# A change to a kernel

A Trainium2 kernel in raw Bass. Each change is traced through the code before it is run; then its result is given, and at the end why.

## The inputs

From the reference program:

~~~python
D_MODEL = 1024
BATCH = 1
SEQ = 512
DEPTH = 1
CHUNK = 64
N_MEM = 256
HEAD_DIM = 64
D_MIX = D_MODEL
FOX_HEADS = D_MIX // 2 // HEAD_DIM
CHK_HEADS = D_MIX // 2 // HEAD_DIM
D_FOX = FOX_HEADS * HEAD_DIM
D_CHK = CHK_HEADS * HEAD_DIM
LEFT_CHUNKS = 8
BAND = (LEFT_CHUNKS + 1) * CHUNK
MAX_REL = 128
N_REL = 2 * MAX_REL + 1
Q_BLOCK = 128
MEM_HEADS = 4
MEM_HEAD_DIM = D_MODEL // MEM_HEADS
D_FF = 4 * D_MODEL
EPS = 1e-6
D_IN = 3 * D_FOX + FOX_HEADS + 3 * D_CHK
DEPTH_2 = 2
N_MIXERS = 2
CONV_WIDTH = 31
HGRN_HEADS = 8
HGRN_DK = D_MODEL // HGRN_HEADS
HGRN_DV = D_MODEL // HGRN_HEADS
FORGET_DIM = HGRN_HEADS * HGRN_DK
D_FF_2 = 4 * D_MODEL
N_CONV_LAYERS = (DEPTH_2 + 1) // 2
N_HGRN_LAYERS = DEPTH_2 // 2
_drawn_inputs = setup_inputs
def setup_inputs(seed=0):
    out = dict(first_inputs(seed))
    for name, value in second_inputs(seed + 1).items():
        if name != "x":
            out[name + "_2"] = value
    return out
def setup_inputs(seed=0):
    import zlib
    import numpy as np
    out = dict(_drawn_inputs(seed))
    spreads = {}
    factors = {'norm1_g_2': 6.932,
     'norm2_g_2': 3.176,
     'ada_b_2': 4.649,
     'conv_dw_b_2': 25.792,
     'conv_ln_g_2': 8.0,
     'conv_ln_b_2': 45.76,
     'hgrn_lb_logits_2': 8.0,
     'hgrn_gn_g_2': 8.0}
    for name, (base, spread) in spreads.items():
        noise = np.random.default_rng([zlib.crc32(name.encode()), seed]).standard_normal(out[name].shape)
        drawn = base * np.exp(spread * noise) if base else spread * noise
        out[name] = __import__('jax').numpy.asarray(drawn.astype(out[name].dtype))
    for name, factor in factors.items():
        out[name] = (out[name] * factor).astype(out[name].dtype)
    return out
~~~

## The kernel

This version passes the check below. Parts that the changes do not touch are left out, as marked.

~~~python
import itertools
from contextlib import ExitStack
import numpy as np
import concourse.bass as bass
from concourse import mybir
F = mybir.dt.float32
FR = mybir.dt.float32r
U32 = mybir.dt.uint32
ALU = mybir.AluOpType
ACT = mybir.ActivationFunctionType
AX = mybir.AxisListType
ADD, MUL, SUB, MAX, MIN = ALU.add, ALU.mult, ALU.subtract, ALU.max, ALU.min
T = 512
KB = 8
EPS = 1e-6
NEG = -1.0e30
# ... lines 17 to 27 stand in the diff
                  ("ff_pre", 8), ("ff_post", 8), ("n1", 16), ("n2", 16), ("ada_b", 96), ("dw", 8 * TAPS),
                  ("dw_b", 8), ("ln_g", 8), ("ln_b", 8), ("lbl", 16), ("gn", 8), ("final", 8), ("c", 8)]:
# ... lines 30 to 34 left out
class Flag:
    def __init__(self, sem):
        self.sem, self.value, self.of, self.counted = sem, 0, {}, False
    def up(self, *key, by=1):
        self.value += by
        self.of[key] = self.value
        return self.sem, by
    def at(self, *key):
        return self.sem, self.of[key] if self.counted else 0
# ... lines 44 to 46 left out
    def wait_ge(self, sem, value):
        if self.e is not None and self.met.get(id(sem), 0) < value:
            self.met[id(sem)] = value
            self.e.wait_ge(sem, value)
# ... lines 51 to 53 left out
    def wait_ge(self, sem, value):
        return self
class Slots:
    def __init__(self, n):
        self.free = [(i, ()) for i in range(n)]
    def get(self):
        return self.free.pop(0)
    def put(self, i, *events):
        self.free.append((i, events))
def run(gen):
    for _ in gen:
        pass
def weave(main, side, ratio, start=0.0):
    acc = start
    for _ in main:
# ... lines 69 to 73 left out
    for _ in side:
# ... lines 75 to 106 left out
    for i, _ in enumerate(rounds):
# ... lines 108 to 112 left out
    for _ in work:
        pass
def direct(blk):
    return blk in (0, KB - 1)
def conv_first(blk):
    return 15 if blk < KB - 1 else 11
# ... lines 119 to 124 left out
class Schedule:
    def __init__(self):
# ... lines 127 to 133 stand in the diff
    def do(self, kind, **kw):
        kw["kind"] = kind
        self.items.append(kw)
    def take(self, name, k0, c0, nc_, ahead=True, keep=False):
        n = len(self.pieces)
        self.pieces.append((name, k0, c0, nc_))
        self.lows(1 if keep else 99)
        if ahead:
            self.highs(n + NSPLIT)
        if n == 0:
            self.lows()
        return n
# ... lines 146 to 169 left out
    def linear(self, tag, name, k0, c0, ncols, src, ev, width=T, nc_=256, before=None, lag=False, fresh=0, hold=1, keep=False, step=2, ahead=True, between=None):
# ... lines 171 to 220 left out
        scale = norm["scale"](0)
        for half in range(2):
# ... lines 223 to 245 left out
        parts = []
# ... lines 247 to 254 left out
        self.piece_done[n] = parts[-1]["key"]
        for p in parts:
            self.lin.put(p["b"], *ev(tag, p["i"], 0, p["b"], p["key"]))
    def linear_tm(self, tag, name, k0, c0, ncols, src, ev, width=T, keep=False):
# ... lines 259 to 272 left out
    def square(self, tag, j, blk, after, last=False, by="pool", half=None):
        if last:
            s, free = self.tmps.get() if half != 1 else (self.tail[0], ())
            self.tail = (s, ("act", "sq", tag, j))
            self.do("square", tag=tag, j=j, blk=blk, s=s, after=after, free=free, add=None, half=half)
            return
        if self.nsq == 0:
            self.do("square", tag=tag, j=j, blk=blk, s=None, after=after, free=self.acc, add=None, half=None)
            self.acc = (("act", "sq", tag, j),)
        else:
            s, free = self.tmps.get() if half != 1 else (self.part[0], ())
            self.do("square", tag=tag, j=j, blk=blk, s=s, after=after, free=free, add=self.acc, by=by, half=half)
            self.to_add = dict(tag=tag, j=j, s=s, add=self.acc)
            if half == 0:
                self.part = (s, ((by, "acc", tag, j, 0),))
                return
            self.tmps.put(s, (by, "acc", tag, j))
# ... lines 290 to 308 stand in the diff
            self.do("busy", tag=tag, n=busy, b=b, after=after)
            self.lin.put(b, ("mm", "busy", tag))
            self.acc = (("mm", "busy", tag),)
    def close_half(self, tag, size, half, out=None):
        b, after = self.lin.get()
        key, tail = ("mm", "sum", tag), self.tail
        self.do("close", tag=tag, size=size, b=b, after=after, total=self.acc if half else self.part[1], tail=tail, key=key,
                rstd_free=() if half else self.rstd_free, out=out, half=half)
        self.lin.put(b, ("act", "ln", tag) if half else ("act", "ln", tag, 0))
        if half:
# ... lines 319 to 332 stand in the diff
            self.ncol += 1
        self.do("soft_max", us=us, add=add)
# ... lines 335 to 338 left out
    def pair(self, g, p, rows):
        blk, id_ = 4 * g + p, (g, p, rows[-1])
# ... lines 341 to 347 left out
        wait = []
# ... lines 349 to 354 left out
        for units in heads:
            slot, free = self.lslots.get()
# ... lines 357 to 399 left out
    def pairs(self):
# ... lines 401 to 403 left out
        for g in range(2):
            for p in range(4):
# ... lines 406 to 412 left out
                    for h in (2 * p, 2 * p + 1):
                        self.do("rel_mask", h=h, sc=h % 2)
# ... lines 415 to 460 stand in the diff
        for j in range(KB):
            s, free = self.tmps.get()
            self.do("mod", tag=tag, j=j, s=s, half=half,
                    after=(*free, (*self.x_event(before, j), *(end if j >= KB - 2 else ()))))
            if j:
                self.do("mod_lo", tag=tag, j=j - 1, s=held, half=half)
                self.tmps.put(held, ("lo", tag, j - 1, *end))
            held = s
            yield
        self.do("mod_lo", tag=tag, j=KB - 1, s=held, half=half)
        self.tmps.put(held, ("lo", tag, KB - 1, *end))
        if half != 0:
            self.rstd_free = (("dve", "mod", tag, KB - 1),)
# ... lines 474 to 477 left out
        return dict(close=lambda half: self.close_half(tag, 1024, half), scale=lambda half: self.scale(tag, before, half),
                    second=second)
    def ffn(self, tag, w1, r1, w2, r2, src, scaled, ev2, between=None, norm=None):
# ... lines 481 to 499 left out
    def to_x(self, tag, gate, before, last, part=0):
        def ev(t, j, b, half=None):
# ... lines 502 to 508 left out
    def build(self):
        do = self.do
# ... lines 511 to 513 left out
        src = ("h", "mix")
# ... lines 515 to 568 left out
        def rest():
            yield from self.linear("q2", "w_in", 0, 256, 256, src, to_q(2), lag=True)
            yield from self.linear("k2", "w_in", 0, 768, 256, src, to_k(2), lag=True)
            yield from self.linear("q4", "w_in", 0, 1544, 256, src, to_q(4), lag=True)
            yield from self.linear("k4", "w_in", 0, 2056, 256, src, to_k(4), lag=True)
            yield from self.linear_tm("v1", "w_in", 0, 2568, 512, src, to_v(1))
            yield from self.linear("q6", "w_in", 0, 1800, 256, src, to_q(6), lag=True)
            for j in range(4):
                do("mem", j=j)
            yield from mem_squares()
            yield from self.linear("k6", "w_in", 0, 2312, 256, src, to_k(6), lag=True)
            yield from mem_kv()
# ... lines 581 to 586 left out
        def mem_kv():
# ... lines 588 to 595 left out
            def to_mv(t, i, c, b, key):
                do("ev_mv", lin=key, i=i, c=c, b=b)
                return (("act", "mv", i, c),)
# ... lines 599 to 607 stand in the diff
                do("mix_lo", j=j - 1, s=held)
                self.tmps.put(held, ("lo", "y", j - 1))
# ... lines 610 to 612 left out
        self.rstd_free = (("dve", "ynorm", KB - 1),)
        def to_block(tag):
            def ev(t, j, b):
                if j == KB - 1:
                    self.square(tag, j, ("bank", b), (("mm", "lin", t, j),), last=True)
                do("ev_block", tag=tag, lin=t, j=j, b=b)
                if j < KB - 1:
# ... lines 620 to 626 stand in the diff
            self.rstd_free = (("dve", "mq", j),)
            return (("dve", "mq", j),)
        queries = (self.linear("mq", "w_mq", 0, 0, 1024, ("h", "mem_pre"), to_mq,
                        before=lambda: self.close("mem_pre", 1024), fresh=4, hold=5))
# ... lines 631 to 657 left out
        for _ in range(12):
            next(queries)
        outward = self.linear("w_mo", "w_mo", 0, 0, 1024, ("h", "mo"), to_block("mem_post"), fresh=2, step=1)
        for n, _ in enumerate(stagger((munit(h, i) for h in range(4) for i in range(4)), 1)):
# ... lines 662 to 667 left out
        def to_y(q):
            def ev(t, j, b):
                do("ev_y", q=q, lin=t, j=j, b=b)
# ... lines 671 to 676 stand in the diff
            do("cond")
# ... lines 678 to 680 left out
            for ch in range(6):
# ... lines 682 to 693 left out
                do("ada_sum", ch=ch, b=b, after=after)
# ... lines 695 to 702 stand in the diff
        shifts, chain, slots, abank = Slots(2), {}, {}, {}
        def to_a(t, j, b):
            abank[t[1]] = b
            return (("dve", "u", t[1]),)
        def to_u(blk):
            def ev(t, j, b):
                s, free = self.tmps.get()
                do("ev_u", lin=t, b=b, s=s, a=abank[blk], blk=blk, after=free)
                self.tmps.put(s, ("dve", "u", blk))
                return (("act", "sig", blk),)
            return ev
        def taps_dve(blk, ks):
            for k in ks:
                if k == 0:
                    chain[blk] = self.obk.get()
                do("tap", blk=blk, k=k, o=chain[blk][0], after=chain[blk][1] if k == 0 else (), last=k == conv_first(blk) - 1)
                if k == conv_first(blk) - 1:
                    self.obk.put(chain[blk][0], ("dve", "tap", blk, k))
        def taps_pe(blk):
            b, free = self.lin.get()
            do("conv_pe", blk=blk, k0=conv_first(blk), slot=slots[blk], b=b, after=free)
            shifts.put(slots[blk], ("mm", "conv", blk))
            return b
        def conv_sum(blk, b):
            do("conv_sum", blk=blk, b=b, taps=conv_first(blk))
            self.lin.put(b, ("dve", "c", blk))
            if blk < EARLY:
# ... lines 730 to 751 stand in the diff
            mu["s"], free = self.tmps.get()
            do("ln_mean", b=mu["b"], after=after, total=self.acc, s=mu["s"], free=free)
# ... lines 754 to 800 stand in the diff
        do("conv_sum", blk=KB - 1, b=last, taps=conv_first(KB - 1))
        self.lin.put(last, ("dve", "c", KB - 1))
        do("ln_var", j=KB - 2, b=vb, after=(), first=False, last=False)
        db, free = self.lin.get()
# ... lines 805 to 812 left out
        b, after = self.lin.get()
# ... lines 814 to 817 left out
        self.acc = (("mm", "mean"),)
# ... lines 819 to 826 left out
        self.rstd_free = (("dve", "lng", KB - 1),)
# ... lines 828 to 833 left out
        src = ("h", "r1")
# ... lines 835 to 946 left out
        final = []
# ... lines 948 to 964 left out
        for _ in range(12 + lead):
# ... lines 966 to 970 left out
        alongside((next(last) for _ in range(7)), self.paced(beside_scan(KB - 1)), [16 / 7.3 * p for p in pace])
# ... lines 972 to 1011 left out
        rb = {}
# ... lines 1013 to 1024 left out
def build_program(nc, a):
    plan = Schedule()
    with ExitStack() as ctx:
        def sem(name):
            return ctx.enter_context(nc.semaphore(name))
        def sb(stack, name, shape, dt=F):
            return stack.enter_context(nc.sbuf_tensor(name, shape, dt))
# ... lines 1032 to 1044 left out
        s_mm = Flag(sem("s_psum_ready"))
        s_whi, s_wlo, s_wlo_pool = (Flag(sem(f"s_weight_{n}")) for n in ("high", "low", "low_by_pool"))
        s_hi, s_lo = Flag(sem("s_block_high")), Flag(sem("s_block_low"))
        s_act, s_dve, s_pool = Flag(sem("s_act_tile")), Flag(sem("s_dve_tile")), Flag(sem("s_pool_tile"))
        flags = {"mm": s_mm, "act": s_act, "dve": s_dve, "pool": s_pool, "hi": s_hi, "lo": s_lo}
        LANDED = 16
        xT = sb(ctx, "xT", [128, KB, T])
# ... lines 1052 to 1056 left out
        tmp = sb(ctx, "tmp", [128, NTMP, T])
        rstd = sb(ctx, "rstd", [128, T])
        nacc = sb(ctx, "nacc", [128, T])
# ... lines 1060 to 1062 left out
        mod = sb(ctx, "mod", [128, 96])
        modA = sb(ctx, "modA", [128, 32])
        ident, ones = cst[:, 0:128], cst[:, 128:256]
        banks = [ctx.enter_context(nc.psum_tensor(f"bank{i}", [128, T], F)) for i in range(8)]
        def vc(name, j):
            return vec[:, VEC[name] + j:VEC[name] + j + 1]
# ... lines 1069 to 1077 left out
        with ExitStack() as st:
            st.enter_context(nc.sbuf_tensor("keep", [128, 26, T], F))
            mP = sb(st, "mP", [128, 2, 2, T])
        with ExitStack() as st:
            hidH = sb(st, "hidH", [128, KB, T], FR)
# ... lines 1083 to 1088 stand in the diff
            uc = sb(st, "uc", [128, KB, T + 31])
            yc = sb(st, "yc", [128, KB, T])
# ... lines 1091 to 1104 left out
        def view(t, offset, dims, p0=0, parts=None):
            base = t[:]
# ... lines 1107 to 1112 stand in the diff
        mq = [qk[:, j, :] for j in range(8)]
        ymix = [qk[:, 12 + j, :] for j in range(4)] + [vt[:, 1, j, :] for j in range(4)]
        cond = small[:, 200:208]
        lb, lo = small[:, 208:216], small[:, 216:224]
        def block(name, j):
            if name in ("ymix", "bank"):
                return ymix[j] if name == "ymix" else banks[j][:]
# ... lines 1120 to 1126 stand in the diff
            return (hidH, hidL) if src[0] == "hid" else (hH, hL)
        def piece(n):
            name, k0, c0, nc_ = plan.pieces[n]
# ... lines 1130 to 1136 left out
        def first_half(x):
            name, k0, c0, nc_ = plan.pieces[0]
# ... lines 1139 to 1159 left out
        def event(ev):
            if ev[0] == "x":
                return s_x[ev[1]], LANDED
            if ev[0] == "rows":
                return s_rows, LANDED
            return flags[ev[0]].at(*ev[1:])
# ... lines 1166 to 1182 left out
        def tensor_program(pe):
            mm = pe.e.matmul
            for it in plan.items:
                kind = it["kind"]
# ... lines 1187 to 1193 stand in the diff
                    c, end = cols(it["half"]) if it.get("half") is not None else (slice(0, it["width"]), ())
                    ready = end if it.get("split") else ()
# ... lines 1196 to 1242 left out
                elif kind == "close_rows":
# ... lines 1244 to 1246 left out
                    pe.wait_ge(*event(it["tail"][1]))
# ... lines 1248 to 1252 left out
                elif kind == "close" and it["total"] is not None:
# ... lines 1254 to 1258 left out
                    if tail is not None:
                        pe.wait_ge(*event((*tail[1], *end)))
                        m = mm(out[:, c], ones, tmp[:, tail[0], c], start=False, stop=True)
                    m.then_inc(*s_mm.up("sum", it["tag"], *end))
                elif kind == "busy":
# ... lines 1264 to 1273 stand in the diff
                    pe.wait_ge(*s_dve.at("k", blk))
                    for u in it["us"]:
                        pb, i, w, c0 = u["pb"], u["i"], u["w"], u["c0"]
# ... lines 1277 to 1279 left out
                elif kind in ("turn", "mturn"):
                    u = it["u"]
                    pe.wait_ge(*s_dve.at("div", u["id"]))
                    c0 = u.get("c0", 0)
# ... lines 1284 to 1430 left out
        def scalar_program(act):
# ... lines 1432 to 1442 left out
            for it in plan.items:
# ... lines 1444 to 1472 left out
                elif kind == "close_rows":
# ... lines 1474 to 1479 left out
                    do(out, out, ACT.Exp, scale=-0.5).then_inc(*s_act.up("row_rstd", it["tag"]))
                elif kind == "close":
                    r = rstd[:]
                    if it["tag"] == "fox":
                        r = yr[:]
                        act.wait_ge(*s_pool.at("bias", (0, 7, 3)))
# ... lines 1486 to 1488 left out
                    root = banks[it["out"][0]][:] if it["out"] else r
# ... lines 1490 to 1492 left out
                    act.wait_ge(*event((*it["key"], *end)))
                    do(r[:, c], banks[it["b"]][:, c], ACT.Ln, bias=vc("eps", 0), scale=1.0 / it["size"]).then_inc(
# ... lines 1495 to 1500 stand in the diff
                elif kind == "out" and it["by"] == "act":
                    store(act, it)
                elif kind == "out_gain":
# ... lines 1504 to 1514 stand in the diff
                    act.wait_ge(*s_act.at("row_rstd", "mix"))
                    do(vt[:, g, i, c:c + 256], banks[it["b"]][:, 0:256], ACT.Copy, scale=small[:, 224 + i:225 + i]).then_inc(
                        *s_act.up("v", g, i, c))
                elif kind == "ev_gate":
# ... lines 1519 to 1524 left out
                    do(e, e, ACT.Exp, scale=-1.0).then_inc(*s_act.up("gate", 2))
                    act.wait_ge(*s_act.at("gate", 2))
                    do(e, e, ACT.Ln, bias=1.0).then_inc(*s_act.up("gate", 3))
                elif kind == "soft_exp":
                    for u in it["us"]:
                        c = u["c"]
                        nm, rs = small[:, c + 1:c + 2], small[:, c + 2:c + 3]
                        c0 = u.get("c0", 0)
                        L = Lb[:, u["l"], c0:c0 + u["w"]]
# ... lines 1534 to 1811 left out
        def vector_program(dve):
            e = dve.e
            for it in plan.items:
# ... lines 1815 to 1849 left out
                    e.scalar_tensor_tensor(out=qk[:, it["blk"], :], in0=banks[it["b"]][:], scalar=0.125, in1=rstd[:],
                                           op0=MUL, op1=MUL).then_inc(*s_dve.up("q", it["blk"]))
# ... lines 1852 to 1856 left out
                    e.tensor_tensor(qk[:, 8 + it["blk"], :], banks[it["b"]][:], rstd[:], MUL).then_inc(
                        *s_dve.up("k", it["blk"]))
# ... lines 1859 to 1916 left out
                    e.tensor_copy(qk[:, it["blk"], :], banks[6 + it["o"]][:]).then_inc(*s_dve.up("y", it["blk"]))
# ... lines 1918 to 1924 left out
                elif kind == "ev_mk":
# ... lines 1926 to 1929 left out
                    dve.wait_ge(*s_pool.at("macc", 7))
                    e.tensor_tensor(mkv[:, j, :], banks[it["b"]][:, 0:256], mr[:, 0:256], MUL).then_inc(*s_dve.up("mk", j))
                elif kind == "mix_norm":
# ... lines 1933 to 1935 left out
                    if j < 4:
                        dve.wait_ge(*s_act.at("rstd", "fox"))
                    else:
                        dve.wait_ge(*s_act.at("rstd", "chk"))
                    dve.wait_ge(*s_dve.at("y", j))
                    e.scalar_tensor_tensor(out=tmp[:, it["s"], :], in0=qk[:, j, :], scalar=vc("mix_out", j),
                                           in1=yr[:] if j < 4 else rstd[:], op0=MUL, op1=MUL).then_inc(
                        *s_dve.up("ynorm", j))
                elif kind == "mix_lo":
# ... lines 1945 to 1950 stand in the diff
                    dve.wait_ge(*s_act.at("rstd", tag))
                    dve.wait_ge(*(s_dve.at("y", 3, j) if tag == "ff_post" else s_act.at("y", tag, j)))
                    for ev in it.get("after", ()):
                        dve.wait_ge(*event(ev))
                    e.scalar_tensor_tensor(out=y if it["z"] is None else banks[it["z"]][:], in0=y, scalar=vc(GAIN[tag], j),
                                           in1=rstd[:] if it["rb"] is None else banks[it["rb"]][:], op0=MUL,
                                           op1=MUL).then_inc(*s_dve.up("post", tag, j))
                elif kind == "post_x" and not it["pool"]:
                    tag, j = it["tag"], it["j"]
                    dve.wait_ge(*s_dve.at("post", tag, j))
                    if tag == "mix_post":
                        dve.wait_ge(s_x[j // 2], LANDED)
                    else:
                        dve.wait_ge(*event(plan.x_event("mem_post" if tag == "ff_post" else "mix_post", j)))
                    z = block(it["src"], j) if it["z"] is None else banks[it["z"]][:]
                    e.tensor_tensor(xT[:, j, :], xT[:, j, :], z, ADD).then_inc(*s_dve.up("x", tag, j))
# ... lines 1967 to 1975 left out
                    e.scalar_tensor_tensor(out=hL[:, j, :], in0=xT[:, j, :], scalar=vc(GAIN[it["nxt"]], j),
                                           in1=hH[:, j, :].bitcast(F), op0=MUL, op1=SUB).then_inc(*s_lo.up(it["nxt"], j))
# ... lines 1978 to 2229 left out
                    e.scalar_tensor_tensor(out=xT[:, j, c], in0=xT[:, j, c], scalar=vc("final", j), in1=banks[it["rb"]][:, c],
                                           op0=MUL, op1=MUL).then_inc(*s_dve.up("out", j, *end))
        def pool_program(pool):
            e = pool.e
            for it in plan.items:
# ... lines 2235 to 2246 left out
                elif kind == "square" and it["add"] is not None and it["by"] == "pool":
                    c, end = cols(it["half"])
                    pool.wait_ge(*s_act.at("sq", it["tag"], it["j"], *end))
                    for ev in it["add"]:
# ... lines 2251 to 2256 stand in the diff
                    L = Lb[:, u["l"], u["c0"]:u["c0"] + w]
                    for ev in u["lfree"]:
# ... lines 2259 to 2261 left out
                    e.tensor_tensor(L, gates(u["sc"])[:, 0:w], mstrip[:, 384 - 128 * i:512], ADD).then_inc(
                        *s_pool.up("bias", u["id"]))
                elif kind == "rel_mask":
                    pool.wait_ge(s_rel[it["sc"]], LANDED * (it["h"] // 2 + 1))
                    e.memset(cneg[0:64, it["sc"], 448:512], NEG).then_inc(*s_pool.up("rel", it["h"]))
                elif kind == "mem_square" and it["j"]:
# ... lines 2268 to 2271 left out
                    else:
                        pool.wait_ge(*s_pool.at("macc", j - 1))
# ... lines 2274 to 2313 left out
                    e.tensor_tensor(out, eye, w, MUL).then_inc(*s_pool.up("wdiag", blk))
# ... lines 2315 to 2320 left out
                        e.tensor_copy(nacc[:], yc[:, blk, :]).then_inc(*s_pool.up("mean", blk))
                    else:
                        e.tensor_tensor(nacc[:], nacc[:], yc[:, blk, :], ADD).then_inc(*s_pool.up("mean", blk))
# ... lines 2324 to 2420 left out
        k0 = conv_first(b)
# ... lines 2422 to 2425 left out
    parts = [_columns(x["g_mix_pre"][0]), bf, np.full((128, 1), EPS, f32), _columns(x["g_fox_out"][0]), _columns(x["g_chk_out"][0]),
             _columns(x["g_mix_post"][0]), _columns(x["g_mem_kv"][0]), _columns(x["g_mem_pre"][0]),
             _columns(x["g_mem_post"][0]), _columns(x["g_ff_pre"][0]), _columns(x["g_ff_post"][0]),
             _columns(x["norm1_g_2"].reshape(-1)), _columns(x["norm2_g_2"].reshape(-1)),
             _columns(x["ada_b_2"].reshape(-1)), dw, _columns(x["conv_dw_b_2"][0]), _columns(x["conv_ln_g_2"][0]),
             _columns(x["conv_ln_b_2"][0]), _columns(x["hgrn_lb_logits_2"].reshape(-1)),
# ... lines 2432 to 2466 left out
~~~

## The check

Each version is built for the chip and then run in the instruction-level simulator with its race detector on. The run must end, and the outputs must be finite and agree with the reference within bounds. A version can fail by a data race, a semaphore race, a deadlock, NaN or inf, wrong values, a read of memory that it has not written, or a refusal by the build. The simulator fills memory that was never written with NaN and refuses most reads of bytes that still belong to an earlier tile.

## Change 1, to the kernel above

~~~diff
--- before.py
+++ after.py
@@ -17,11 +17,13 @@
 NRAW, NSPLIT, NTMP = 2, 3, 5
 TAPS = 31
 QUADS = 5
-BY_POOL = (0, 2, 4, 5)
+BY_POOL = (1, 3, 5, 7)
 BUSY = 3
 EARLY = 6
+AHEAD = (0, 0, 2, 4, 6, 8, 9, 3)
 OUT_POOL = 2
-RW, RM = 1.87, 0.52
+RW, RM = 1.87, 0.62
+JOIN_BUSY = 6
 VEC = {}
 _n = 0
 for _name, _w in [("mix_pre", 8), ("bf", 1), ("eps", 1), ("mix_out", 8), ("mix_post", 8), ("mem_kv", 8), ("mem_pre", 8), ("mem_post", 8),
@@ -127,7 +129,8 @@
         self.items, self.pieces, self.piece_done = [], [], {}
         self.made, self.owed, self.due = 0, [], []
         self.lin, self.obk, self.tmps = Slots(6), Slots(2), Slots(NTMP)
-        self.acc, self.nsq, self.tail, self.direct, self.rstd_free = (), 0, None, None, ()
+        self.acc, self.nsq, self.tail, self.rstd_free = (), 0, None, ()
+        self.tails = {}
         self.ncol, self.nbusy, self.hidden = 0, 0, None
         self.to_add, self.beside = None, None
         self.build()
@@ -290,19 +293,14 @@
             self.acc = ((by, "acc", tag, j),)
         self.nsq += 1
     def close(self, tag, size, busy=0, out=None):
-        if self.direct is not None:
-            b, after, total, tail = self.direct[0], (), None, None
-            key = self.direct[1]
-            self.direct = None
-        else:
-            b, after = self.lin.get()
-            total, tail, key = self.acc, self.tail, ("mm", "sum", tag)
-            self.tail = None
-            if tail is not None:
-                self.tmps.put(tail[0], key)
+        b, after = self.lin.get()
+        total, tail, key = self.acc, self.tail, ("mm", "sum", tag)
+        self.tail = None
+        if tail is not None:
+            self.tmps.put(tail[0], key)
         self.do("close", tag=tag, size=size, b=b, after=after, total=total, tail=tail, key=key, rstd_free=self.rstd_free,
                 out=out, half=None)
-        self.lin.put(b, ("act", "ln", tag))
+        self.lin.put(b, ("act", "xsq" if tag == "ff_pre" else "ln", tag))
         self.acc, self.nsq = (key,), 0
         if busy:
             b, after = self.lin.get()
@@ -319,14 +317,6 @@
             self.tail = None
             self.tmps.put(tail[0], key)
             self.acc, self.nsq = (key,), 0
-    def square_mm(self, tag, j):
-        if j == 0:
-            self.direct_bank = self.lin.get()
-        s, free = self.tmps.get()
-        b, after = self.direct_bank
-        self.do("square_mm", tag=tag, j=j, b=b, after=after, s=s, free=free)
-        self.tmps.put(s, ("mm", "sqm", tag, j))
-        self.direct = (b, ("mm", "sqm", tag, j))
     def softmax(self, us, add):
         for u in us:
             u["c"] = 4 * (self.ncol % 16)
@@ -415,46 +405,71 @@
                 for rows in ((0, 1), (2,), (3,)):
                     yield self.pair(g, p, rows)
     def post_pre(self, tag, nxt, src):
-        if nxt is None:
-            rb, free = self.lin.get()
-            self.close(tag, 1024, busy=BUSY, out=(rb, free))
-            for j in range(KB):
-                pool = j in BY_POOL
-                z, free = (None, ()) if pool else self.lin.get()
-                self.do("post", tag=tag, src=src, j=j, rb=rb, z=z, after=free)
-                self.do("post_x", tag=tag, src=src, j=j, pool=pool, z=z)
-                if not pool:
-                    self.lin.put(z, ("dve", "x", tag, j))
-            for j in range(KB):
-                self.square_mm(tag, j)
-            self.lin.put(rb, ("dve", "post", tag, KB - 1))
-        else:
-            self.close(tag, 1024, busy=BUSY)
-            add = {}
-            for j in range(KB):
-                self.do("post", tag=tag, src=src, j=j, rb=None, z=None)
-                if j:
-                    self.do("pre_lo", tag=tag, nxt=nxt, j=j - 1)
-                self.do("post_x", tag=tag, src=src, j=j, pool=False, z=None)
-                self.do("pre_hi", tag=tag, nxt=nxt, j=j)
-                if j < 4:
-                    self.to_add = None
-                    self.square(nxt, j, ("xT", j), (self.x_event(tag, j),), by="dve")
-                    add[j + 2], self.to_add = self.to_add, None
-                if add.get(j) is not None:
-                    self.do("add_square", **add[j])
-            self.do("pre_lo", tag=tag, nxt=nxt, j=KB - 1)
-            def rest():
-                for j in range(4, KB):
-                    self.square(nxt, j, ("xT", j), (self.x_event(tag, j),))
-            self.beside = rest
+        self.close(tag, 1024, busy=BUSY)
+        add = {}
+        for j in range(KB):
+            self.do("post", tag=tag, src=src, j=j, rb=None, z=None)
+            if j:
+                self.do("pre_lo", tag=tag, nxt=nxt, j=j - 1)
+            self.do("post_x", tag=tag, src=src, j=j, pool=False, z=None)
+            self.do("pre_hi", tag=tag, nxt=nxt, j=j)
+            if j < 4:
+                self.to_add = None
+                self.square(nxt, j, ("xT", j), (self.x_event(tag, j),), by="dve")
+                add[j + 2], self.to_add = self.to_add, None
+            if add.get(j) is not None:
+                self.do("add_square", **add[j])
+        self.do("pre_lo", tag=tag, nxt=nxt, j=KB - 1)
+        def rest():
+            for j in range(4, KB):
+                self.square(nxt, j, ("xT", j), (self.x_event(tag, j),))
+        self.beside = rest
         self.rstd_free = (("dve", "post", tag, KB - 1),)
     def x_event(self, tag, j):
         pool = tag == "ff_post" and j in BY_POOL
         return ("pool" if pool else "dve", "x", tag, j)
-    def mod_norm(self, tag, before):
-        self.close(tag, 1024, busy=BUSY)
-        run(self.scale(tag, before, None))
+    def join_part(self, j):
+        for kind, key in (("cross", ("dve", "cross")), ("gsq", ("act", "gsq"))):
+            s, free = self.tmps.get() if j else (None, ())
+            self.do(kind, j=j, s=s, free=free)
+            if j == KB - 1:
+                self.tails[kind] = s
+            elif j:
+                self.tmps.put(s, ("dve" if kind == "cross" else "pool", kind + "_sum", j))
+    def join(self):
+        (by, fy), (bq, fq), (bp, fp), (rb, fr), (w, fw) = (*(self.lin.get() for _ in range(4)), self.tmps.get())
+        self.do("join", by=by, bq=bq, bp=bp, rb=rb, w=w, after=(*fy, *fq, *fp), root_free=fr, sum_free=fw, total=self.acc,
+                ty=self.tail[0], tq=self.tails["gsq"], tp=self.tails["cross"], rstd_free=self.rstd_free)
+        for s, key in ((self.tail[0], "y"), (self.tails["gsq"], "q"), (self.tails["cross"], "p")):
+            self.tmps.put(s, ("mm", "join", key))
+        self.lin.put(by, ("act", "ln", "ff_post"))
+        self.lin.put(bq, ("dve", "join", 0))
+        self.lin.put(bp, ("dve", "join", 1))
+        self.tail, self.nsq = None, 0
+        b, after = self.lin.get()
+        self.do("busy", tag="join", n=JOIN_BUSY, b=b, after=after, x=True)
+        self.lin.put(b, ("mm", "busy", "join"))
+        self.acc = (("mm", "join", "y"),)
+        def post(j):
+            if j < KB:
+                self.do("post", tag="ff_post", src="yff", j=j, rb=rb, z=None)
+        def add(j):
+            if j < KB:
+                self.do("post_x", tag="ff_post", src="yff", j=j, pool=j in BY_POOL, z=None)
+        for j in range(2):
+            post(j)
+            add(j)
+        for j in range(KB):
+            s, free = self.tmps.get()
+            self.do("mod", tag="c1", j=j, s=s, half=None, after=(*free, self.x_event("ff_post", j)))
+            post(j + 2)
+            self.do("mod_lo", tag="c1", j=j, s=s, half=None)
+            self.tmps.put(s, ("lo", "c1", j))
+            add(j + 2)
+            if j == 2:
+                self.tmps.put(w, ("act", "ln", "c1"))
+        self.lin.put(rb, ("dve", "post", "ff_post", KB - 1))
+        self.rstd_free = (("dve", "mod", "c1", KB - 1),)
     def scale(self, tag, before, half):
         end = (0,) if half == 0 else ()
         held = None
@@ -599,9 +614,10 @@
             yield from self.linear_tm("mv", "w_mv", 0, 0, 1024, ("h", "mem"), to_mv, width=256)
             yield from self.linear("mk", "w_mk", 0, 0, 1024, ("h", "mem"), to_mk, width=256, lag=True)
         alongside(stagger(self.pairs(), 2, second=True), rest(), [RW])
-        self.close("chk", 512, busy=BUSY)
         held = None
         for j in range(KB):
+            if j == 2:
+                self.close("chk", 512)
             s, free = self.tmps.get()
             do("mix_norm", j=j, s=s, after=free)
             if j:
@@ -620,7 +636,7 @@
                     self.square(tag, j, ("ymix", j), (("act", "y", tag, j),))
                 return (("act", "y", tag, j),)
             return ev
-        run(self.linear("w_out", "w_out", 0, 0, 1024, ("h", "y"), to_block("mix_post"), fresh=2))
+        run(self.linear("w_out", "w_out", 0, 0, 1024, ("h", "y"), to_block("mix_post"), fresh=4))
         self.post_pre("mix_post", "mem_pre", "ymix")
         def to_mq(t, j, b):
             do("ev_mq", lin=t, j=j, b=b)
@@ -671,6 +687,7 @@
                 who = "act" if q == 0 else "dve"
                 if q == 3:
                     self.square("ff_post", j, ("yff", j), ((who, "y", q, j),), last=j == KB - 1)
+                    self.join_part(j)
                 return ((who, "y", q, j),)
             return ev
         def ada():
@@ -695,8 +712,7 @@
                 self.lin.put(b, ("act", "arow", ch))
                 yield
         run(weave(self.ffn("ff_pre", "w_ff1", 0, "w_ff2", 0, ("h", "ff_pre"), True, to_y), ada(), RM, start=-12.0))
-        self.post_pre("ff_post", None, "yff")
-        self.mod_norm("c1", "ff_post")
+        self.join()
         do("ada_mod", ch=5)
         src = ("h", "c1")
         do("pads")
@@ -730,22 +746,28 @@
                 do("mean", blk=blk, after=self.acc)
                 self.acc = (("pool", "mean", blk),)
         def both():
-            ns = [self.take("conv_in", 0, c, 128, ahead=c == 0) for c in (0, 1024)]
+            ns = [self.take("conv_in", 0, c, 256, ahead=c == 0) for c in (0, 1024)]
             parts = []
-            for n, t in zip(ns, "ag"):
-                b, free = self.lin.get()
-                parts.append(dict(n=n, m=0, b=b, after=free, key=("lin", (t, 0), 0), j=0))
+            for blk in range(2):
+                for n, t in zip(ns, "ag"):
+                    b, free = self.lin.get()
+                    parts.append(dict(n=n, m=128 * blk, b=b, after=free, key=("lin", (t, blk), 0), j=0))
             for k in range(0, KB, 2):
-                do("lin", nc=128, src=src, width=T, parts=parts, ks=(k, k + 1))
+                do("lin", nc=256, src=src, width=T, parts=parts, ks=(k, k + 1))
                 if k == 2:
                     self.lows()
             for n in ns:
-                self.piece_done[n] = parts[1]["key"]
-            for p, ev in zip(parts, (to_a, to_u(0))):
+                self.piece_done[n] = parts[-1]["key"]
+            for p, ev in zip(parts, (to_a, to_u(0), to_a, to_u(1))):
                 self.lin.put(p["b"], *ev(p["key"][1], 0, p["b"]))
             self.highs(ns[1] + NSPLIT)
-            do("shift_first", blk=0, slot=slots[0], after=())
             self.lows()
+        def copies(blk, free):
+            if direct(blk):
+                do("shift_first", blk=blk, slot=slots[blk], after=free)
+            else:
+                do("park", blk=blk)
+            do("shift", blk=blk, slot=slots[blk], after=free)
         mu = {}
         def mean():
             mu["b"], after = self.lin.get()
@@ -754,47 +776,46 @@
             for j in range(EARLY):
                 do("ln_centre", j=j, **mu)
             self.tmps.put(mu["s"], ("pool", "cen", EARLY - 1))
-        for blk in range(KB):
+        def diagonal(blk):
             slots[blk], free = shifts.get()
+            do("wdiag", blk=blk, k0=conv_first(blk), slot=slots[blk], after=free)
+            return free
+        frees = [diagonal(blk) for blk in range(2)]
+        both()
+        for blk in range(2):
+            copies(blk, frees[blk])
+        taps_dve(0, range(conv_first(0)))
+        sums = {}
+        for blk in range(2, KB):
             final = blk == KB - 1
-            if blk:
-                run(self.linear(("a", blk), "conv_in", 0, 128 * blk, 128, src, to_a, nc_=128, keep=final))
-                do("wdiag", blk=blk, k0=conv_first(blk), slot=slots[blk], after=free)
-                if final:
-                    mean()
-                    for j in range(3):
-                        do("ln_square", j=j)
-                    owed, self.owed = self.owed, []
-                run(self.linear(("g", blk), "conv_in", 0, 1024 + 128 * blk, 128, src, to_u(blk), nc_=128,
-                                keep=final, ahead=not final))
-            else:
-                do("wdiag", blk=blk, k0=conv_first(blk), slot=slots[blk], after=free)
-                both()
-            if not direct(blk):
-                do("park", blk=blk)
+            run(self.linear(("a", blk), "conv_in", 0, 128 * blk, 128, src, to_a, nc_=128, keep=final))
             if final:
-                do("shift_first", blk=blk, slot=slots[blk], after=free)
-            do("shift", blk=blk, slot=slots[blk], after=free)
+                mean()
+                for j in range(3):
+                    do("ln_square", j=j)
+                owed, self.owed = self.owed, []
+            run(self.linear(("g", blk), "conv_in", 0, 1024 + 128 * blk, 128, src, to_u(blk), nc_=128, keep=final,
+                            ahead=not final))
+            for j in (0, 1) if blk == 2 else (blk - 1,):
+                sums[j] = taps_pe(j)
+            copies(blk, diagonal(blk))
             if final:
                 for j in range(3, EARLY):
                     do("ln_square", j=j)
                 self.owed = owed
                 self.highs(len(self.pieces) - 1 + NSPLIT)
-            if blk:
-                b = taps_pe(blk - 1)
-            early = 5 if blk < KB - 1 else 3
-            taps_dve(blk, range(early))
-            if blk:
-                conv_sum(blk - 1, b)
-            if blk < KB - 1:
-                taps_dve(blk, range(early, conv_first(blk)))
+            if blk == 2:
+                conv_sum(0, sums[0])
+            taps_dve(blk - 1, range(AHEAD[blk - 1], conv_first(blk - 1)))
+            conv_sum(blk - 1, sums[blk - 1])
+            taps_dve(blk, range(AHEAD[blk]))
         self.lows()
         do("ln_centre", j=KB - 2, **mu)
         do("ln_square", j=KB - 2)
         vb, vfree = self.lin.get()
         for j in range(EARLY):
             do("ln_var", j=j, b=vb, after=vfree, first=j == 0, last=False)
-        taps_dve(KB - 1, range(3, conv_first(KB - 1)))
+        taps_dve(KB - 1, range(AHEAD[KB - 1], conv_first(KB - 1)))
         last = taps_pe(KB - 1)
         do("ln_centre", j=KB - 1, **mu)
         self.lin.put(mu["b"], ("dve", "cen", KB - 1))
@@ -1083,6 +1104,7 @@
             hidL = sb(st, "hidL", [128, KB, T], FR)
             yff = sb(st, "yff", [128, KB, T])
             araw = sb(st, "araw", [128, 2, 2048])
+            xsq = sb(st, "xsq", [128, T])
             aacc = sb(st, "aacc", [128, 2048])
             arow = sb(st, "arow", [128, 512])
         with ExitStack() as st:
@@ -1107,6 +1129,7 @@
             step, n = base.ap[0]
             return bass.AP(tensor=base.tensor, offset=offset + p0 * step, ap=[[step, parts or n], *dims])
         yr = mstrip
+        psum, qsum = araw[:, 0, 0:T], araw[:, 0, T:2 * T]
         memx = [qk[:, 8 + j, :].rearrange("p (b t) -> p b t", b=2) for j in range(4)]
         mkv = qk[:, 8:12, :].rearrange("p a (b t) -> p (a b) t", b=2)
         mvv = vt[:, 0, :, :].rearrange("p a t -> p (a t)").rearrange("p (m n) -> p m n", m=2)
@@ -1120,7 +1143,7 @@
             return {"xT": xT, "qk": qk, "yff": yff}[name][:, j, :]
         def by_pool(n):
             name, k0, c0, nc_ = plan.pieces[n]
-            return name == "conv_in" or name == "conv_out" and c0 < 512
+            return name == "conv_in" and nc_ == 128 or name == "conv_out" and c0 < 512
         def low(n):
             return s_wlo_pool if by_pool(n) else s_wlo
         def operand(src):
@@ -1187,7 +1210,7 @@
                 for ev in it.get("after", ()) if kind in ("scores", "turn", "mscores", "mturn", "mvalues", "close",
                                                           "close_rows", "busy", "mem_close", "ada_sum",
                                                           "conv_pe", "ln_mean", "ln_rest", "diag", "level",
-                                                          "turn_keys", "states", "hout", "hsum", "square_mm") else ():
+                                                          "turn_keys", "states", "hout", "hsum", "join") else ():
                     pe.wait_ge(*event(ev))
                 if kind == "lin":
                     nc_, src = it["nc"], it["src"]
@@ -1264,10 +1287,21 @@
                     for i in range(it["n"]):
                         m = mm(banks[it["b"]][:], ones, xT[:, 0, :] if it.get("x") else nacc[:], start=True, stop=True)
                     m.then_inc(*s_mm.up("busy", it["tag"]))
-                elif kind == "square_mm":
-                    pe.wait_ge(*s_act.at("sqm", it["tag"], it["j"]))
-                    mm(banks[it["b"]][:], ones, tmp[:, it["s"], :], start=it["j"] == 0, stop=it["j"] == KB - 1).then_inc(
-                        *s_mm.up("sqm", it["tag"], it["j"]))
+                elif kind == "join":
+                    by, bq, bp = (banks[it[x]][:] for x in ("by", "bq", "bp"))
+                    for ev in it["total"]:
+                        pe.wait_ge(*event(ev))
+                    mm(by, ones, nacc[:], start=True, stop=False)
+                    pe.wait_ge(*s_dve.at("cross_sum", KB - 2))
+                    mm(bp, ones, psum, start=True, stop=False)
+                    pe.wait_ge(*s_act.at("sq", "ff_post", KB - 1))
+                    mm(by, ones, tmp[:, it["ty"], :], start=False, stop=True).then_inc(*s_mm.up("join", "y"))
+                    pe.wait_ge(*s_pool.at("gsq_sum", KB - 2))
+                    mm(bq, ones, qsum, start=True, stop=False)
+                    pe.wait_ge(*s_act.at("gsq", KB - 1))
+                    mm(bq, ones, tmp[:, it["tq"], :], start=False, stop=True).then_inc(*s_mm.up("join", "q"))
+                    pe.wait_ge(*s_dve.at("cross", KB - 1))
+                    mm(bp, ones, tmp[:, it["tp"], :], start=False, stop=True).then_inc(*s_mm.up("join", "p"))
                 elif kind == "scores":
                     blk = it["blk"]
                     pe.wait_ge(*s_dve.at("q", blk))
@@ -1495,6 +1529,9 @@
                         *s_act.up("ln", it["tag"], *end))
                     act.wait_ge(*s_act.at("ln", it["tag"], *end))
                     do(root[:, c], r[:, c], ACT.Exp, scale=-0.5).then_inc(*s_act.up("rstd", it["tag"], *end))
+                    if it["tag"] == "ff_pre":
+                        act.wait_ge(*event(plan.x_event("mem_post", KB - 1)))
+                        do(xsq[:], banks[it["b"]][:], ACT.Copy).then_inc(*s_act.up("xsq", it["tag"]))
                     if it["tag"] == "final":
                         act.wait_ge(*s_act.at("rstd", "final", *end))
                         do(r[:, c], r[:, c], ACT.Exp, scale=-0.5).then_inc(*s_act.up("rstd_sb", "final", *end))
@@ -1504,11 +1541,34 @@
                     j = it["j"]
                     act.wait_ge(*s_act.at("sq", "m2x", j))
                     do(xT[:, j, :], xT[:, j, :], ACT.Copy, scale=vc("final", j)).then_inc(*s_act.up("out_gain", j))
-                elif kind == "square_mm":
+                elif kind == "gsq":
+                    j = it["j"]
                     for ev in it["free"]:
                         act.wait_ge(*event(ev))
-                    act.wait_ge(*event(plan.x_event(it["tag"], it["j"])))
-                    do(tmp[:, it["s"], :], xT[:, it["j"], :], ACT.Square).then_inc(*s_act.up("sqm", it["tag"], it["j"]))
+                    act.wait_ge(*s_dve.at("y", 3, j))
+                    if j == 0:
+                        act.wait_ge(*s_dve.at("ada", 5, KB - 1, 1))
+                    do(tmp[:, it["s"], :] if j else qsum, yff[:, j, :], ACT.Square, scale=vc("ff_post", j)).then_inc(
+                        *s_act.up("gsq", j))
+                elif kind == "join":
+                    for ev in it["rstd_free"]:
+                        act.wait_ge(*event(ev))
+                    act.wait_ge(*s_mm.at("join", "y"))
+                    do(rstd[:], banks[it["by"]][:], ACT.Ln, bias=vc("eps", 0), scale=1.0 / 1024).then_inc(
+                        *s_act.up("ln", "ff_post"))
+                    for ev in it["root_free"]:
+                        act.wait_ge(*event(ev))
+                    for ev in it["sum_free"]:
+                        act.wait_ge(*event(ev))
+                    act.wait_ge(*s_act.at("ln", "ff_post"))
+                    do(tmp[:, it["w"], :], rstd[:], ACT.Exp, scale=-0.5).then_inc(*s_act.up("root", "ff_post"))
+                    do(banks[it["rb"]][:], rstd[:], ACT.Exp, scale=-0.5).then_inc(*s_act.up("rstd", "ff_post"))
+                    act.wait_ge(*s_act.at("rstd", "ff_post"))
+                    act.wait_ge(*s_dve.at("join", 4))
+                    do(rstd[:], tmp[:, it["w"], :], ACT.Ln, bias=vc("eps", 0), scale=1.0 / 1024).then_inc(
+                        *s_act.up("ln", "c1"))
+                    act.wait_ge(*s_act.at("ln", "c1"))
+                    do(rstd[:], rstd[:], ACT.Exp, scale=-0.5).then_inc(*s_act.up("rstd", "c1"))
                 elif kind == "ev_v":
                     g, i, c = it["g"], it["i"], it["c"]
                     act.wait_ge(*s_mm.at(*it["lin"]))
@@ -1945,6 +2005,37 @@
                     j = it["j"]
                     dve.wait_ge(*s_hi.at("y", j))
                     e.tensor_tensor(hL[:, j, :], tmp[:, it["s"], :], hH[:, j, :].bitcast(F), SUB).then_inc(*s_lo.up("y", j))
+                elif kind == "cross":
+                    j = it["j"]
+                    for ev in it["free"]:
+                        dve.wait_ge(*event(ev))
+                    dve.wait_ge(*s_dve.at("y", 3, j))
+                    dve.wait_ge(*event(plan.x_event("mem_post", j)))
+                    if j == 0:
+                        dve.wait_ge(*s_dve.at("ada", 5, KB - 1, 1))
+                    out = tmp[:, it["s"], :] if j else psum
+                    e.scalar_tensor_tensor(out=out, in0=yff[:, j, :], scalar=vc("ff_post", j), in1=xT[:, j, :],
+                                           op0=MUL, op1=MUL).then_inc(*s_dve.up("cross", j))
+                    if 0 < j < KB - 1:
+                        dve.wait_ge(*s_dve.at("cross", j))
+                        e.tensor_tensor(psum, psum, out, ADD).then_inc(*s_dve.up("cross_sum", j))
+                elif kind == "join":
+                    w, root = tmp[:, it["w"], :], banks[it["rb"]][:]
+                    dve.wait_ge(*s_act.at("root", "ff_post"))
+                    dve.wait_ge(*s_mm.at("join", "q"))
+                    e.tensor_tensor(w, banks[it["bq"]][:], w, MUL).then_inc(*s_dve.up("join", 0))
+                    dve.wait_ge(*s_mm.at("join", "p"))
+                    dve.wait_ge(*s_dve.at("join", 0))
+                    e.scalar_tensor_tensor(out=w, in0=banks[it["bp"]][:], scalar=2.0, in1=w, op0=MUL, op1=ADD).then_inc(
+                        *s_dve.up("join", 1))
+                    dve.wait_ge(*s_act.at("rstd", "ff_post"))
+                    dve.wait_ge(*s_dve.at("join", 1))
+                    e.tensor_tensor(w, root, w, MUL).then_inc(*s_dve.up("join", 2))
+                    dve.wait_ge(*s_dve.at("join", 2))
+                    dve.wait_ge(*s_act.at("xsq", "ff_pre"))
+                    e.tensor_tensor(w, w, xsq[:], ADD).then_inc(*s_dve.up("join", 3))
+                    dve.wait_ge(*s_dve.at("join", 3))
+                    e.tensor_scalar(w, w, 0.0, None, MAX).then_inc(*s_dve.up("join", 4))
                 elif kind == "post":
                     tag, j = it["tag"], it["j"]
                     y = block(it["src"], j)
@@ -2251,6 +2342,14 @@
                         pool.wait_ge(*event(ev))
                     e.tensor_tensor(nacc[:, c], nacc[:, c], tmp[:, it["s"], c], ADD).then_inc(
                         *s_pool.up("acc", it["tag"], it["j"], *end))
+                elif kind == "gsq" and 0 < it["j"] < KB - 1:
+                    j = it["j"]
+                    pool.wait_ge(*s_act.at("gsq", j))
+                    if j == 1:
+                        pool.wait_ge(*s_act.at("gsq", 0))
+                    else:
+                        pool.wait_ge(*s_pool.at("gsq_sum", j - 1))
+                    e.tensor_tensor(qsum, qsum, tmp[:, it["s"], :], ADD).then_inc(*s_pool.up("gsq_sum", j))
                 elif kind == "bias" and it["u"]["g"] == 0:
                     u = it["u"]
                     i, w = u["i"], u["w"]
~~~

### Trace

1. Hunks in diff order.
   - Constants: BY_POOL becomes (1,3,5,7). AHEAD and JOIN_BUSY=6 are new, and RM is 0.62.
   - Schedule: `self.direct` goes and `tails` is added.
   - `close`: the direct path goes, and the ff_pre bank is released by ("act","xsq").
   - `square_mm` is removed. `post_pre` keeps only its `nxt` form.
   - `join_part` and `join` are new. They use four lin banks, tmp slots, rstd, psum/qsum, a busy on xT, and interleaved post/post_x/mod.
   - The "chk" close moves to j==2 of mix_norm without busy, and w_out has fresh=4.
   - to_y calls `join_part`.
   - Convolution: blocks 0 and 1 are projected together, wdiag comes earlier, and taps are split by AHEAD.
   - Buffers: xsq [128,512] is new, and psum/qsum are views of araw. `by_pool` narrows to nc_==128.
   - PE, ACT, DVE and Pool each gain branches for cross, gsq and join.

2. Algebra of the join. With r the ff_post root, the new x is x + r·g·y. Its square sum is xsq + 2r·Σgyx + r²·Σ(gy)². DVE forms w=q·r, then 2p+w, then root·w, then +xsq, then max 0. ACT applies Ln with 1/1024 and eps, then Exp(-0.5). The values match. Each DVE operation has one PSUM operand, which is legal, and Pool touches only SBUF.

3. Accumulators.
   - `cross` at j=0 writes psum. For j=1 it writes a tmp, waits on cross 1 and adds. For j=6 it gives cross_sum 6. For j=7 the tmp goes to `tails`.
   - PE waits `cross_sum` KB-2=6 before reading psum, and cross 7 for the tail. The gsq chain has the same shape: Pool waits gsq 0 and gsq 1 on trip 1, then gsq_sum j-1.
   - Each tmp is released on its sum event. Nothing is left unordered.

4. Do psum and qsum collide with araw's ada traffic? ACT and DVE both wait `("ada", 5, KB - 1, 1)` at j=0, the key named for the last ada product. A DVE wait on its own later instruction would hang, so plan order matters. Four q, each with two 1024-column linears of 4 pieces by 8 steps, but 20 steps in all for the very first (fresh=4), make about 244 main steps. From -12, ratio 0.62 reaches side step 112, which holds the last ada product, near step 200, and the last w2 begins near 212. The weave body and ada loop are partly left out, so this is an estimate. It points to no hang.

5. xsq. The ff_pre close writes it after `wait_ge(*event(plan.x_event("mem_post", KB - 1)))`, and DVE waits `("xsq", "ff_pre")` before join step 3. The bank is not released before the copy. The layout after xsq moves aacc and arow by 2 KiB. What lay there earlier is in omitted lines, so no finding rests on it.

6. Slots in `join`. NTMP is 5: the y tail, cross 7 and gsq 7 hold three, and w takes a fourth. Six lin banks: four are taken, and the busy gets one of the other two. w is released at j==2 with ("act","ln","c1"), whose Ln reads it. ACT's reads of w and DVE's writes are chained by root and by join 4. No cycle appears: ACT gives root and rstd before waiting on join 4, and DVE needs only those two.

7. The busy item is `self.do("busy", tag="join", n=JOIN_BUSY, b=b, after=after, x=True)`. The PE branch reads `xT[:, 0, :] if it.get("x") else nacc[:]`, so six matmuls stream xT block 0 right after the join sums. The bank's `after` was recorded before any ff_post item. The completion is `s_mm.up("busy", "join")`. Who next writes xT[:,0,:]? `add(0)` does: `post_x` with j=0. Block 0 is not in (1,3,5,7), so DVE issues `e.tensor_tensor(xT[:, j, :], xT[:, j, :], z, ADD)`.

8. Does any wait put that write behind the busy?
   - post_x waits `s_dve.at("post", tag, j)` and x_event("mem_post", 0).
   - post 0 waits `s_act.at("rstd", "ff_post")` and `s_dve.at("y", 3, 0)`, and its `after` list is absent.
   - ACT's rstd waits on mm ("join","y"), the older free events of rb and w, and rstd_free.
   - DVE's earlier join steps wait on mm ("join","q") and ("join","p"), both raised by matmuls issued before the busy ones.
   - The busy value on s_mm is higher than all of these, and no DVE or ACT wait up to post_x 0 names it.
   
   Could the released bank carry the order? `self.lin.put(b, ("mm", "busy", "join"))` binds only a later taker of the bank, and both posts use z=None. Could nacc's guard carry it? `self.acc` is ("mm","join","y"), not the busy event, unlike in `close`. The edge does not exist.

9. Is the overlap real in time? The Trainium skill's overview says engines are independent processors ordered only through semaphores. After join "p", DVE has steps 1 to 4, post 0 and then post_x 0, each over 512 columns. ACT interleaves nothing that must follow the busy. PE meanwhile streams six fp32 512-column matmuls over the same bytes. Even where timing happened to separate them, a read by PE and a write by DVE on xT[:,0,:] stay unordered. The busy result is unused, so values would survive, but a race detector judges the accesses. The older `close` busy read nacc, and its next writer was bound by `self.acc = (("mm", "busy", tag),)`.

10. Convolution, briefly. `both` takes two 256-column pieces, giving four parts on four banks, and abank is recorded per block by `t[1]`. conv_pe for 0 and 1 comes during blk 2, before `diagonal(2)` takes a shift slot, so slots 0 and 1 are refilled after ("mm","conv",·). AHEAD[0] is 0, but block 0's whole chain runs before the loop. Its block 1 entry is 0, so range(0,15) runs in blk 2. The last entry 3 meets range(3,11). obk is taken at k==0 each time. Nothing fails there.

11. Moved chk close. mix_norm 0 and 1 need only the fox rstd (j<4), and chk is first read at j=4, after the close at j==2. It closes.

12. Weighing. The schedule-dependent places in steps 4 and 5 look ordered, as far as printed. The xT block 0 read by the join busy against DVE post_x 0 has no ordering on any schedule. The forecast is a data race reported on xT between PE and DVE.

Verdict before the run: it fails with a data race (chance of passing: 10 in 100).

### Result

The version failed with a data race.

~~~text
RaceCondition: Single-core race (core 0)
WRITE(xT) without proper synchronization with prior op READ(xT) which is PE instruction #3817, but this WRITE is only synchronized with PE instructions through #3811.
Prior Instruction I-12451 :  PE Matmult out=[dt.float32@bank0_set:[[512, 128], [1, 512]]] in=[dt.float32@xT_set:[[4096, 128], [1, 512]], dt.float32@cst_set+128:[[256, 128], [1, 128]]] start_tensor_calc=True stop_tensor_calc=True tile_size=(128, 128) tile_position=(0, 0)  update:S[s_psum_ready]++1
Current Instruction I-3036 : DVE TensorTensor wait:S[s_dve_tile]>=616 out=[dt.float32@xT_set:[[4096, 128], [1, 512]]] in=[dt.float32@xT_set:[[4096, 128], [1, 512]], dt.float32@yff_set:[[4096, 128], [1, 512]]] op=AluOpType.add  update:S[s_dve_tile]++1
~~~

## Trying a fix

Steps 7 and 8 found this fault. PE #3817 is the last of the six join-busy matmuls reading `xT`; I-3036 is DVE's `post_x` 0 add, synchronized only through #3811, the join's last sum. The repair makes the busy read `nacc` and binds its next writer through `self.acc`.

~~~diff
--- before.py
+++ after.py
@@ -448,7 +448,7 @@
         self.tail, self.nsq = None, 0
         b, after = self.lin.get()
-        self.do("busy", tag="join", n=JOIN_BUSY, b=b, after=after, x=True)
+        self.do("busy", tag="join", n=JOIN_BUSY, b=b, after=after)
         self.lin.put(b, ("mm", "busy", "join"))
-        self.acc = (("mm", "join", "y"),)
+        self.acc = (("mm", "busy", "join"),)
         def post(j):
             if j < KB:
~~~

The six matmuls now read `nacc`, complete since the join waited on its total, and no `post_x` touches it. Its next printed writer, `mean` for block 0, takes `after=self.acc`, now the busy event, and follows later PE convolution work anyway. No slot or buffer is added. The remaining risk is a second fault behind the first: the `xsq` layout, reuse of `araw` or the convolution order, parts of which stand in left-out lines. Chance of passing: 82 in 100.

The patched version passed the check.

The pass confirms the fault and the cure: the two edits restore the pattern of `close`, the busy work and the join stay, and of the change only the busy's read of `xT` and the old `self.acc` binding go. That `mean` 0 waits on `after` rests on left-out Pool lines, and neither edit was tested alone. By the code, a wait on the busy event before `post_x` 0 would also order that write; it was not run. The patched version was not run on a chip.

## Why change 1 failed

A read on one engine must be ordered, by a wait or a chain of waits, before a later overwrite on another; the message shows this, and the Trainium skill's overview page says that engines order only through semaphores. Before the change, `post_pre` called `close` with `busy=BUSY`, whose filler never read `xT`.

On a chip no harm to values follows from the code: the busy output is never read, and the bank's next taker waits for the busy event.

The trace in hindsight. The forecast of a data race was right, by the true cause. Steps 7 and 8 decided it.

Step 2 is false where it says "Each DVE operation has one PSUM operand". Join 0, 1 and 2 have one; join 3 and 4 have none, so the legality conclusion stands.

Step 7's "recorded before any ff_post item" is unsupported, since `to_y` emits ff_post squares before banks are released; nothing depends on it. Step 1's "wdiag comes earlier" holds only for block 1. Block 0's place before `both()` is unchanged, and from block 2 on `copies(blk, diagonal(blk))` puts it after both linears, where it used to stand between them. No conclusion rested on it. Step 1's last line is also too wide: PE gains only the join branch, ACT gsq and join, DVE cross and join, and Pool only gsq.

Step 6's "DVE needs only those two" leaves out ACT's `xsq` and PE's sums q and p, on which DVE's join also waits. All three are raised without a wait on join 4, so there is still no cycle.

Step 4 rested on an estimate over left-out weave and ada lines, and step 5 left an omitted layout open. The patched version's pass, with those lines unchanged, settles both doubts for the simulator, as it does for the slots and the convolution.

To carry over. When an instruction is given a new read of a live tensor, even filler whose result is discarded, check that the next writer of those bytes on another engine is ordered after the last such read, by its own wait or through a chain of waits; an event stored only on the output bank binds only that bank's next taker.
